# A change to a kernel

A Trainium2 kernel in raw Bass. Each change is traced through the code before it is run; then its result is given, and at the end why.

## The inputs

From the reference program:

~~~python
D_MODEL = 1024
BATCH = 1
SEQ = 1024
DEPTH = 1
DEC_BATCH = 8
DEC_SEQ = 1
PAST_LEN = 8192
PAGE_SIZE = 128
HG_DK = 64
HG_DV = 64
HG_HEADS = D_MODEL // 256
HG_KW = HG_HEADS * HG_DK
HG_WIDTH = HG_HEADS * HG_DV
HG_CHUNK = 16
MB_HEADDIM = 64
MB_HEADS = D_MODEL // 128
MB_DINNER = MB_HEADS * MB_HEADDIM
MB_GROUPS = 2
MB_DSTATE = 64
MB_CONV = 4
MB_CONV_DIM = MB_DINNER + 2 * MB_GROUPS * MB_DSTATE
MB_CHUNK = 128
RW_HEAD = 64
RW_HEADS = D_MODEL // 256
RW_WIDTH = RW_HEADS * RW_HEAD
RW_W_LORA = 32
RW_A_LORA = 32
RW_G_LORA = 64
RW_SHIFT_DIM = 3 * RW_WIDTH + RW_W_LORA + RW_A_LORA + RW_G_LORA
RW_GN_EPS = 64e-5
MIX_WIDTH = HG_WIDTH + MB_DINNER + RW_WIDTH
HG_IN = 2 * HG_KW + 2 * HG_WIDTH
MB_IN = MB_DINNER + MB_CONV_DIM + MB_HEADS
IN_DIM = HG_IN + MB_IN + RW_SHIFT_DIM
D_FF = ((8 * D_MODEL // 3 + 255) // 256) * 256
N_MOD = 6
RMS_EPS = 1e-6
kernel_name = "hymba_hgrn2_ssd_rwkv7_adaln_step"
~~~

The reference program's inputs, by name, type and shape:

~~~text
x_prompt: float32 [1, 1024, 1024]
x_sample: float32 [8, 1, 1024]
state_hgrn: float32 [1, 8, 4, 64, 64]
state_ssm: float32 [1, 8, 8, 64, 64]
state_conv: float32 [1, 8, 3, 768]
state_wkv: float32 [1, 8, 4, 64, 64]
state_shift: float32 [1, 8, 896]
c_prompt: float32 [1, 1024]
c_sample: float32 [8, 1024]
w_ada: float32 [1, 1024, 6144]
b_ada: float32 [1, 6144]
g_norm1: float32 [1, 1024]
w_in: float32 [1, 1024, 3208]
hg_lb_logits: float32 [1, 256]
hg_norm_g: float32 [1, 256]
mb_conv_w: float32 [1, 4, 768]
mb_conv_b: float32 [1, 768]
mb_dt_bias: float32 [1, 8]
mb_A_log: float32 [1, 8]
mb_D: float32 [1, 8]
mb_norm_g: float32 [1, 512]
rw_mu: float32 [1, 896]
rw_w0: float32 [1, 256]
rw_w2: float32 [1, 32, 256]
rw_a0: float32 [1, 256]
rw_a2: float32 [1, 32, 256]
rw_g2: float32 [1, 64, 256]
rw_k_k: float32 [1, 256]
rw_k_a: float32 [1, 256]
rw_r_k: float32 [1, 4, 64]
rw_ln_g: float32 [1, 256]
rw_ln_b: float32 [1, 256]
w_out: float32 [1, 1024, 1024]
g_norm2: float32 [1, 1024]
w_gate: float32 [1, 1024, 2816]
w_up: float32 [1, 1024, 2816]
w_down: float32 [1, 2816, 1024]
g_final: float32 [1024]
~~~

## The kernel

This version passes the check below. Parts that the changes do not touch are left out, as marked.

~~~python
from contextlib import ExitStack
import concourse.bass as bass
from concourse import mybir
F32 = mybir.dt.float32
F32R = mybir.dt.float32r
ALU = mybir.AluOpType
ACT = mybir.ActivationFunctionType
AX = mybir.AxisListType
P = 128
D = 1024
KT = D // P
SEQ = 1024
NS = 8
T = SEQ + NS
NCH = 3
CH = T // NCH
BLK = 128
NB = SEQ // BLK
# ... lines 19 to 22 left out
GROUPS = [[4, 4, 4, 4, 3, 3], [6, 6, 5, 5], [6, 6, 5, 5]]
GSLOTS = 8
AFTER = 2
FC0 = [0, 384, 704]
FCW = [384, 320, 328]
FB = T - FC0[1]
NORMS = [3, 4, 6, 5, 7, 8]
# ... lines 30 to 121 left out
def kernel_program(nc, ins, outs):
    (y_p, y_s, hg_p, hg_s, ssm_p, ssm_s, conv_p, conv_s, wkv_p, wkv_s, shift_p, shift_s) = outs
    (x_prompt, x_sample, state_hgrn, state_ssm, state_conv, state_wkv, state_shift, c_prompt, c_sample, w_ada, b_ada,
     g_norm1, w_in, hg_norm_g, mb_conv_w, mb_conv_b, mb_dt_bias, mb_A_log, mb_D, mb_norm_g, rw_mu, rw_w0, rw_w2, rw_a0,
     rw_a2, rw_g2, rw_k_k, rw_k_a, rw_r_k, rw_ln_g, rw_ln_b, w_out, g_norm2, w_gate, w_up, w_down, g_final) = ins
# ... lines 127 to 135 left out
    UNITS, N1 = dense_plan()
# ... lines 137 to 140 left out
    QUANTA, FIRSTQ, LASTQ = [], {}, {}
    u = 0
    while u < len(UNITS):
# ... lines 144 to 150 left out
        else:
            QUANTA += [(u, c) for c in chunks(u)]
        LASTQ[u] = len(QUANTA) - 1
        u += 1
    SPLIT = [u for u, (k, _) in enumerate(UNITS) if k != 'ada']
    SIDX = {u: i for i, u in enumerate(SPLIT)}
    QP1 = LASTQ[SPLIT[sum(u < N1 for u in SPLIT) - 1]] + 1
# ... lines 158 to 163 stand in the diff
        kind, arg = UNITS[u]
# ... lines 165 to 171 stand in the diff
    def evac_engine(q):
        kind = UNITS[QUANTA[q][0]][0]
        if kind == 'gate':
            return 'dve' if q < QJ else 'act'
        return 'dve' if kind in ('out', 'up', 'down') else 'ada' if kind == 'ada' else 'act'
    EV = {'act': [], 'dve': [], 'ada': []}
    for q, (u, _) in enumerate(QUANTA):
        if UNITS[u][0] != 'ada' or UNITS[u][1][1:] == (KT - 1, 1):
            EV[evac_engine(q)].append(q)
    EVN = {q: i + (2 if e == 'ada' else 1) for e in EV for i, q in enumerate(EV[e])}
# ... lines 182 to 185 left out
    SQN = [(3 if UNITS[QUANTA[q][0]][0] == 'out' else 6) + QUANTA[q][1] for q in SQUARED]
    SQEND = {n: max(i for i, m in enumerate(SQN) if m == n) + 1 for n in NORMS}
# ... lines 188 to 192 left out
    with ctx:
        def sem(name):
            return ctx.enter_context(nc.semaphore(name))
        lo = nc.sbuf_base
        hi = nc.sbuf_usable_end
        class Region:
            def __init__(self, base, limit):
                self.at, self.limit = -(-base // 64) * 64, limit
            def t(self, name, shape, dtype=F32, size=4):
                n = size
                for s in shape[1:]:
                    n *= s
                self.at = -(-self.at // 32) * 32
                out = nc.alloc_sbuf_tensor_at(name, shape, dtype, offset=self.at)
                self.at += n
                assert self.at <= self.limit, (name, self.at, self.limit)
                return out
        keep = Region(lo, hi)
        ident = keep.t("ident", [P, P])
        ones = keep.t("ones", [P, P])
# ... lines 213 to 215 left out
        CST = keep.t("CST", [P, 4])
        MOD = keep.t("MOD", [P, 48, 9])
# ... lines 218 to 233 left out
        h_at = keep.at
# ... lines 235 to 237 left out
        h_end = hreg.at
# ... lines 239 to 376 left out
        SSA = r2b.t("SSA", [P, FCW[0]])
        RBA = r2b.t("RBA", [P, FCW[0]])
# ... lines 379 to 404 left out
        r3 = Region(h_at, h_end)
# ... lines 406 to 409 left out
        SSB = r3.t("SSB", [P, FCW[1]])
        RBB = r3.t("RBB", [P, FCW[1]])
        SS = [t[:, 0:FCW[c]] for c, t in enumerate((SSA, SSB, SSA))]
        RB = [t[:, 0:FCW[c]] for c, t in enumerate((RBA, RBB, RBA))]
# ... lines 414 to 417 left out
        SW1 = r3.t("SW1", [P, 1024])
        STK = r3.t("STK", [NS, 1024])
        STKW = r3.t("STKW", [NS, 6 * 256])
        STOKEN = r3.t("STOKEN", [NS, 768])
        SWV = r3.t("SWV", [P, 336])
        SV1 = r3.t("SV1", [P, 128])
        SV2 = r3.t("SV2", [P, 192])
# ... lines 425 to 431 stand in the diff
        def hcols(c):
            return (HBH, HBL, slice(0, FCW[1])) if c == 1 else (HAH, HAL, slice(0, FCW[c]))
        def gcols(c, t):
            if c == 0:
                return MIXR[:, t, 0:FCW[0]], MIXR[:, 4 + t, 0:FCW[0]]
            return MIXR[:, t, 0:FCW[c]], MIXR[:, t, FC0[1]:FC0[1] + FCW[c]]
        def xtile(i):
            return (XTA, i * BLK) if i < 3 else (XTB, i * BLK - FC0[1])
# ... lines 440 to 448 left out
        BK8 = [ctx.enter_context(nc.psum_tensor(f"bank{i}", [P, 512], F32)) for i in range(8)]
        def par(name, j=0, n=1):
            return PAR[:, COL[name] + j:COL[name] + j + n]
# ... lines 452 to 461 left out
        dense_done = sem("dense_done")
        evac = {'act': sem("evac_act"), 'dve': sem("evac_dve"), 'ada': sem("evac_ada")}
# ... lines 464 to 474 left out
        t_sum = sem("t_sum")
# ... lines 476 to 479 left out
        n_tot = sem("n_tot")
        n_rs = sem("n_rs")
        n_h = sem("n_h")
# ... lines 483 to 537 left out
        pre_dma = sem("pre_dma")
        mix_hi = sem("mix_hi")
        mix_lo = sem("mix_lo")
        ga_sig = sem("ga_sig")
        ya_turned = sem("ya_turned")
# ... lines 543 to 548 stand in the diff
        dhead_loaded = sem("dhead_loaded")
        ident_built = sem("ident_built")
        cst_built = sem("cst_built")
        c_sig = sem("c_sig")
        smp_dma2 = sem("smp_dma2")
# ... lines 554 to 563 left out
        act_own = sem("act_own")
# ... lines 565 to 568 left out
            def link(ins):
                count[0] += 1
                ins.then_inc(own, 1)
                eng.wait_ge(own, count[0])
            return link
        def end_phase(eng, k, wait=True):
# ... lines 575 to 668 left out
        for item in rw_list:
# ... lines 670 to 680 left out
            if item[0] in ('rw_lin', 'rw_inv2', 'rw_lora', 'rw_inv3') and silu and (
                    item[1] >= (4 if item[0] in ('rw_lin', 'rw_lora') else 3)):
                PLAN1.append(('silu', silu.pop(0)))
        assert not silu
        fill1(len(left))
        PLAN1.append(('ev', QP1 - 1))
        PLAN1.append(('rw_final', 0))
        PLAN2 = [('pre', 0), ('hg_logits', 0), ('mb_turn', 0), ('hg_gate', 0), ('hg_levels', 0)]
        late = list(range(QP1, QP2))
        ffn = [('mixsplit', 0), ('split', n1s), ('split', n1s + 1), ('pause', 0)]
# ... lines 691 to 697 stand in the diff
            NOW[('up', (0, FIRST_F[0][g + 1] - 1))] = [('pause', 0)]
        def norm_in(n):
            return [None, ('sum', n), None, ('scaled', (n, 0)), ('scaled', (n, 1)), ('head', n), ('rest', (n, 0)),
                    ('rest', (n, 1))]
        def norm_out(n, tiles):
            return [None, ('sum', n), None, ('normed', (n, 0)), ('normed', (n, 1))] + [None] * (12 if n == 6 else 1) + [
                ('ya', (i, h)) for i in tiles for h in range(2)]
        EARLY = {('out', (1, KT - 1)): norm_in(4), ('out', (2, KT - 1)): norm_in(5),
                 ('down', (0, len(GROUPS[0]) - 1, KT - 1)): norm_out(6, range(3)),
                 ('down', (1, len(GROUPS[1]) - 1, KT - 1)): norm_out(7, range(3, 5))}
        for q in range(QP2, len(QUANTA)):
            unit = UNITS[UNITS_OF(q)]
            ffn += AT.get(unit, [])
            if unit_k(UNITS_OF(q)) == KT and q < QJ:
                ffn += [('half', (q, 0)), ('half', (q, 1))]
            else:
                ffn.append(('half', (q, None)))
            queued.append(q)
# ... lines 716 to 728 stand in the diff
            PLAN2.append(item)
            upto = n1s
            if item[0] == 'half' and item[1][1] != 0 and not joined:
                upto = SIDX[UNITS_OF(item[1][0])] + 2
            elif item[0] == 'ev' and joined:
                upto = SIDX[UNITS_OF(item[1])] + 3
            while NEXT[0] <= min(upto, len(SPLIT) - 1):
                PLAN2.append(('split', NEXT[0]))
# ... lines 737 to 796 left out
        for i in range(len(SPLIT)):
            n = NSPL1 if i < n1s or PLAN2.index(('split', i)) < joined_at else NSPL3
            slot = min(range(n), key=lambda x: slot_user.get(x, -1))
            SLOT.append(slot)
            SPREV.append(slot_user.get(slot))
            slot_user[slot] = i
        LO_BY = {}
        for arg in range(n1s):
            LO_BY[arg] = 'dve' if arg == 0 or FIRSTQ[SPLIT[arg - 1]] < q_rw_end else 'pool'
# ... lines 806 to 812 stand in the diff
        def _(sp):
            sp.dma_start(C9[0:1, 0, :], c_prompt).then_inc(c_loaded, 16)
            sp.dma_start(C9[1:9, 0, :], c_sample).then_inc(c_loaded, 16)
            for i in range(9):
                if i < NB:
                    sp.dma_start(XTOK[i][:, :], x_prompt[0, i * BLK:(i + 1) * BLK, :]).then_inc(x_first[i], 16)
                else:
                    sp.dma_start(XTOK[i][0:NS, :], x_sample[:, 0, :]).then_inc(x_first[i], 16)
            for k in range(KT):
                sp.dma_start(ADAW[k][:, :], w_ada[0, k * P:(k + 1) * P, 0:2048]).then_inc(ada_loaded[k], 16)
            for u in range(len(UNITS)):
                if u >= NRAW:
                    if UNITS[u - NRAW][0] == 'ada':
                        sp.wait_ge(dense_done, LASTQ[u - NRAW] + 1)
# ... lines 827 to 832 stand in the diff
            link = linker(pool, pool_own)
            def load_x(i, bufs):
                if i >= 11:
                    pool.wait_ge(x_turned, i - 1)
                dst = bufs[(i - 9) % 2]
                if i % 9 < NB:
# ... lines 839 to 847 left out
            g.memset(CST[:, 3:4], 1.0).then_inc(cst_built, 1)
# ... lines 849 to 872 left out
            g.tensor_copy(HMK[96:P, 5, :], ident[96:P, 96:P]).then_inc(consts_built, 1)
# ... lines 874 to 944 left out
            pool.dma_start(DTB[:, :], mb_dt_bias.broadcast_to([P, 8])).then_inc(pre_dma, 16)
            pool.dma_start(AEX[:, :], mb_A_log.broadcast_to([P, 8])).then_inc(pre_dma, 16)
# ... lines 947 to 968 left out
            pool.wait_ge(pre_dve, PRE_DVE.index('twice') + 1)
# ... lines 970 to 976 left out
            for what, arg in PLAN2:
# ... lines 978 to 1007 left out
                elif what == 'sr5':
                    pool.wait_ge(smp_dma, 3 * 16)
                    pool.dma_start(SWV[:, 0:320], rw_key.rearrange("b (h x) -> (b h) x", h=4).unsqueeze(
                        1).broadcast_to([4 * NS, 4, 320])).then_inc(smp_dma2, 16)
                    pool.dma_start(SWV[:, 320:336], rw_val.rearrange("b (x v) -> (b x) v", v=16)).then_inc(smp_dma2, 16)
                elif what == 'sh5':
# ... lines 1014 to 1016 left out
                    pool.dma_start(SV1[:, 64:128], hg_vec[3].rearrange("b (h v) -> (b h) v", h=4).unsqueeze(
                        1).broadcast_to([4 * NS, 4, 64])).then_inc(hs_dma2, 16)
                elif what == 'sr6':
                    pool.wait_ge(ms_dma, 3 * 16)
                    pool.dma_start(SV2[:, 128:160], mb_x.rearrange("b (x p) -> (b x) p", p=32)).then_inc(ms_dma2, 16)
                    for v in range(2):
                        pool.dma_start(SV2[:, 160 + v:161 + v], dts[v].rearrange("b x -> (b x)").unsqueeze(1)).then_inc(
# ... lines 1024 to 1056 left out
                elif what == 'mix_final':
                    pool.wait_ge(hg_dve, step(HG_DVE, 'out', NB - 1))
                    load_x(12, XTOK3)
                    load_x(13, XTOK3)
                    for h in range(2):
                        pool.dma_start(hg_p[0, 0].rearrange("(j h) k v -> h k j v", h=2)[h],
                                       HSH[64 * h:64 * h + 64, 4, :, :]).then_inc(out_dma, 16)
                    pool.wait_ge(fin_dve, 2)
                    for r in range(2):
# ... lines 1066 to 1083 stand in the diff
            def turn(out, in_, n):
                return nc.tensor.transpose(out, in_, ident[0:n, 0:n])
            def turn_x(i, bufs):
                b0 = 3 + 2 * (i % 2) if i < 9 else 0
# ... lines 1088 to 1102 left out
            def dense(q, half=None):
# ... lines 1104 to 1106 left out
                if PREV[q] is not None and half != 1:
                    pe.wait_ge(evac[evac_engine(PREV[q])], EVN[PREV[q]])
                if kind == 'ada':
# ... lines 1110 to 1113 left out
                    last.then_inc(dense_done, 1)
# ... lines 1115 to 1121 left out
                if kind in ('out', 'gate'):
                    ready = [mix_lo, n_lo][kind == 'gate']
                    pe.wait_ge(ready, c + 1 + (6 if kind == 'gate' else 0))
# ... lines 1125 to 1147 left out
                if half != 0:
                    last.then_inc(dense_done, 1)
            part = [None, KT]
            def piece():
# ... lines 1152 to 1157 left out
                if k == 0:
                    pe.wait_ge(evac[evac_engine(PREV[q])], EVN[PREV[q]])
# ... lines 1160 to 1166 left out
                if k == KT - 1:
                    last.then_inc(dense_done, 1)
# ... lines 1169 to 1172 left out
            def ada_turn(a_):
                pe.wait_ge(ada_out, a_ + 1)
                for t in range(4):
                    last = turn(BK8[ADB[a_]][:, t * P:(t + 1) * P], (ADT0 if a_ == 0 else ADT2)[:, t * P:(t + 1) * P], P)
                last.then_inc(ada_turned, 1)
            def chunk_sum(n):
# ... lines 1179 to 1187 stand in the diff
                if h:
                    pe.wait_ge(y_act, i + 1)
                elif i:
                    pe.wait_ge(y_dve, i)
                t, t0 = xtile(i)
                for k in range(4 * h, 4 * h + 4):
                    last = turn(BK8[7][:, (k % 4) * P:(k % 4 + 1) * P], t[:, k, t0:t0 + BLK], P)
# ... lines 1195 to 1202 left out
            for i in range(9):
                pe.wait_ge(x_scaled, i + 1)
                turn_x(i, XTOK)
                if i == 2:
                    pe.wait_ge(par_loaded, 16 * len(ROWS1 + ROWS2))
                    turn(BK8[7][:, 128:128 + NR1], PV[0:NR1, 0, :], NR1)
                    turn(BK8[7][:, 256:256 + NR2], PV[0:NR2, 1, :], NR2).then_inc(par_turned, 1)
# ... lines 1210 to 1224 left out
            def dt_proj():
                pe.wait_ge(evac['act'], EVN[LASTQ[7]])
                for i in range(9):
                    t0 = i * P if i < 8 else T - P
# ... lines 1229 to 1363 left out
            def rws0():
                pe.wait_ge(rwf_dve, step(RWF_DVE, 'clamped', NB - 1))
# ... lines 1366 to 1368 left out
            def rw_final():
                pe.wait_ge(rwp_dve, step(RWP_DVE, 'out', NB - 1))
# ... lines 1371 to 1396 left out
            def pre():
                pe.wait_ge(pre_dve, PRE_DVE.index('dta') + 1)
# ... lines 1399 to 1461 left out
            def mb(stage, b):
# ... lines 1463 to 1466 left out
                if stage == 'turn':
                    if b:
                        pe.wait_ge(mb_dve, step(MB_DVE, 'S', b - 1))
                    else:
                        pe.wait_ge(silu_m, 24)
                        pe.wait_ge(pre_dve, PRE_DVE.index('es') + 1)
                        pe.wait_ge(pre_act, PRE_ACT.index('ed') + 1)
# ... lines 1474 to 1509 left out
            def sample(what):
                S = BK8[6]
                if what in S_USERS[1:]:
                    pe.wait_ge(*S_READ[S_USERS.index(what) - 1][1])
                if what in ('sm1', 'sm2'):
                    r = int(what[2]) - 1
                    if r == 0:
                        pe.wait_ge(silu_m, 24)
                        pe.wait_ge(pre_dve, PRE_DVE.index('nabs') + 1)
# ... lines 1519 to 1572 left out
                elif what == 'sm9':
                    pe.wait_ge(*ms_at('act')('squared'))
                    for gr in range(2):
                        for t in range(2):
                            last = mm(S[:, gr * NS:(gr + 1) * NS], ones[:, :], ST4[:, 2 * gr + t, :], start=(t == 0),
                                      stop=(t == 1))
                    last.then_inc(ms_pe, 1)
            def mix_final():
                pe.wait_ge(mb_dve, step(MB_DVE, 'out', NB - 1))
                for a in range(2):
# ... lines 1583 to 1600 stand in the diff
                    pre()
                elif what == 'mm':
                    dense(arg)
                elif what == 'adt':
# ... lines 1605 to 1607 left out
                elif what == 'sum':
# ... lines 1609 to 1619 left out
                    mix_final()
                elif what == 'mark':
                    pe.drain().then_inc(phase, 1)
                elif what == 'join':
# ... lines 1624 to 1631 stand in the diff
            link = linker(act, act_own)
            loaded = [None]
            def tables(name):
                if loaded[0] != name:
                    loaded[0] = name
                    a.preload_act_table_set(name)
            LN_EXP, LN_SET = 'natural_log_exp_and_others', 'natural_log'
            GATES_SET, SILU_SET = 'sigmoid_and_others', 'silu_and_others'
            HP = [slice(0, 64), slice(64, P)]
            def split_hi(i):
# ... lines 1642 to 1644 left out
                if SPREV[i] is not None:
                    act.wait_ge(dense_done, LASTQ[SPLIT[SPREV[i]]] + 1)
                a.copy(w_split(i)[0][:, 0:nk, :], RAW[u % NRAW][:, 0:nk, :]).then_inc(w_hi, 1)
            def bring_out(q):
# ... lines 1649 to 1654 left out
                if kind == 'gate':
                    n = GATES.index(q)
                    if n >= 2:
                        act.wait_ge(evac['dve'], EVN[UPS[n - 2]])
                    tables(SILU_SET)
                    act.wait_ge(dense_done, q + 1)
                    a.activation(SGF[n % 2][:, 0:FCW[c]], bank[:, 0:FCW[c]], ACT.Silu).then_inc(evac['act'], 1)
# ... lines 1662 to 1668 left out
                act.wait_ge(dense_done, q + 1)
                if kind == 'rw':
                    a.copy(PR[:, t, 1 + c * CH:1 + (c + 1) * CH], bank[:, 0:CH]).then_inc(evac['act'], 1)
                elif kind == 'dt':
                    a.copy(DTF[:, cols], bank[0:8, 0:CH]).then_inc(evac['act'], 1)
                elif kind in ('hgg', 'z'):
                    a.copy(MIX[:, t + (2 if kind == 'z' else 0), cols], bank[:, 0:CH]).then_inc(evac['act'], 1)
                else:
                    r = STAGED.index(q)
                    a.copy(STG[r % 2][:, 3:3 + CH], bank[:, 0:CH]).then_inc(evac['act'], 1)
                    if kind == 'hg':
                        act.wait_ge(evac['act'], EVN[q])
                        act.dma_start(hgd[t, :, cols], STG[r % 2][:, 3:3 + CH]).then_inc(stg_out[r % 2], 16)
            def ada_act(g):
                q = EV['ada'][g - 1]
                act.wait_ge(dense_done, q + 1)
                a.copy(ADT2[:, :], BK8[ADB[g]][:, :]).then_inc(ada_out, 1)
            def x_half(i, dst, t0):
# ... lines 1687 to 1689 left out
                a.copy(dst[:, 0:4, t0:t0 + n], BK8[b0][:, :].rearrange("p (k t) -> p k t", k=4)[:, :, 0:n]).then_inc(
                    x_act, 1)
            def gate_scale(q):
                n = GATES.index(q)
                act.wait_ge(evac['dve'], EVN[q])
                link(a.activation(SGF[n % 2][:, :], GU[n % 2][:, :], ACT.Exp, scale=-1.0))
                link(a.activation(SGF[n % 2][:, :], SGF[n % 2][:, :], ACT.Ln, bias=1.0))
                a.activation(SGF[n % 2][:, :], SGF[n % 2][:, :], ACT.Exp, scale=-1.0).then_inc(ga_sig, 1)
            def tile_squares(q):
# ... lines 1699 to 1701 left out
                act.wait_ge(evac['dve'], EVN[q])
                if i >= 2:
                    act.wait_ge(t_sum, i - 1)
                x, cols = xcols(c)
                a.activation(SQT[i % 2][:, 0:FCW[c]], x[:, t, cols], ACT.Square).then_inc(t_sq, 1)
            def norm_scale(n):
                act.wait_ge(n_tot, NORMS.index(n) + 1)
                c = n % 3
                tables(LN_EXP)
                link(a.activation(RB[c], BK8[7][:, 0:FCW[c]], ACT.Ln, bias=CST[:, 2:3],
                                  scale=1.0 / D))
                a.activation(RB[c], RB[c], ACT.Exp, scale=-0.5).then_inc(n_rs, 1)
            def head(n):
                act.wait_ge(n_h, 6 + NORMS.index(n) + 1)
# ... lines 1716 to 1719 left out
                for k in range(KT):
                    last = a.activation(hi_[:, k, cols.start:cols.start + w], h[:, k, 0:w], ACT.Identity,
                                        bias=MOD[:, 24 + k, 0:1])
# ... lines 1723 to 1725 left out
            def gu_head(n):
                u, c = QUANTA[UPS[n]]
                t = gate_slot(*UNITS[u][1])
                act.wait_ge(evac['dve'], EVN[UPS[n]])
                a.copy(gcols(c, t)[0], GU[n % 2][:, 0:FCW[c]]).then_inc(gu_hi, 1)
            def ffn_step(what, arg):
# ... lines 1732 to 1741 left out
                elif what == 'mixsplit':
                    if arg == 0:
                        act.wait_ge(ada_turned, 3)
                    elif arg == 2:
# ... lines 1746 to 1748 left out
                        act.wait_ge(dense_done, UPS[FF // P - 1] + 1)
                    hi_, _, cols = hcols(arg)
                    a.copy(hi_[:, :, cols], MIX[:, :, FC0[arg]:FC0[arg] + FCW[arg]]).then_inc(mix_hi, 1)
# ... lines 1752 to 1757 left out
            def first_hi(c, half):
                r = slice(4 * half, 4 * half + 4)
                act.wait_ge(n_h, 2 * c + half + 1)
                a.copy(HHI[:, r, c * CH:(c + 1) * CH], H1[c % 2][:, r, :]).then_inc(n_hi, 1)
# ... lines 1762 to 1766 left out
            act.dma_start(DHEAD[:, :], mb_D.broadcast_to([P, 8])).then_inc(dhead_loaded, 16)
# ... lines 1768 to 1771 left out
            for i in range(9):
# ... lines 1773 to 1775 left out
                a.activation(RST[0:n, i:i + 1], RST[0:n, i:i + 1], ACT.Exp, scale=-0.5).then_inc(x_rs, 1)
# ... lines 1777 to 1779 left out
            a.copy(ADT0[:, :], BK8[1][:, :]).then_inc(ada_out, 1)
# ... lines 1781 to 1788 left out
            def gates(w, gt, sg=SG):
                for j in range(2):
                    a.activation(sg[:, j, 0:w], BK8[2][:, j * BLK:j * BLK + w], ACT.Sigmoid, bias=par('rw_w0', j))
                    a.activation(sg[:, 2 + j, 0:w], BK8[2][:, (2 + j) * BLK:(2 + j) * BLK + w], ACT.Sigmoid,
                                 bias=par('rw_a0', j))
                return a.copy(gt[:, :, 0:w], BK8[3][:, 0:2 * BLK].rearrange("p (j t) -> p j t", j=2)[:, :, 0:w])
            def kk_scale(last):
# ... lines 1796 to 1800 left out
                if last:
                    a.activation(SRS[:, :, :], SRS[:, :, :], ACT.Exp, scale=-0.5, bias=CST[:, 1:2]).then_inc(smp_act, 1)
# ... lines 1803 to 1807 left out
            def rw(stage, b):
# ... lines 1809 to 1833 left out
                elif stage == 'rs':
                    act.wait_ge(*F('clamped'))
                    kk_scale(b == NB - 1).then_inc(rwf_act, 1)
                elif stage == 'decay':
# ... lines 1838 to 1842 left out
                    a.activation(BM[:, :, :], BM[:, :, :], ACT.Exp).then_inc(rwf_act, 1)
# ... lines 1844 to 1848 left out
                elif stage == 'turn2':
                    act.wait_ge(*T_('vturned'))
                    a.copy(UV[:, :, :].rearrange("p c t -> p (c t)"), BK8[6][:, :]).then_inc(rw_act, 1)
                elif stage[:3] == 'inv':
                    act.wait_ge(*T_(f'P{stage[3]}'))
                    a.copy(PS[:, :, :].rearrange("p c t -> p (c t)"), BK8[4][:, 0:256]).then_inc(rw_act, 1)
                elif stage == 'fold':
                    act.wait_ge(*T_('T1'))
                    a.copy(T1S[:, :, :].rearrange("p c t -> p (c t)"), BK8[5][:, 0:256]).then_inc(rw_act, 1)
                    act.wait_ge(*T_('PT'))
                    a.copy(PTS[:, :, :].rearrange("p c t -> p (c t)"), BK8[6][:, 0:256]).then_inc(rw_act, 1)
# ... lines 1860 to 1876 left out
            def pre():
# ... lines 1878 to 1885 left out
                a.activation(AEX[:, :], AEX[:, :], ACT.Exp).then_inc(pre_act, 1)
                act.wait_ge(pre_dve, PRE_DVE.index('nabs') + 1)
                link(a.activation(DTE[:, :, :], DTN[:, :, :], ACT.Exp))
                a.activation(DTE[:, :, :], DTE[:, :, :], ACT.Ln, bias=1.0).then_inc(pre_act, 1)
                act.wait_ge(pre_dve, PRE_DVE.index('dta') + 1)
                a.activation(DTE[:, :, :], DTA[:, :, :], ACT.Exp).then_inc(pre_act, 1)
                act.wait_ge(pre_dve, PRE_DVE.index('es') + 1)
                a.activation(ES[:, :, :], ES[:, :, :], ACT.Exp)
                a.activation(ED[:, :, :].rearrange("p b h -> p (b h)"), BK8[4][:, 64:128], ACT.Exp).then_inc(pre_act, 1)
# ... lines 1895 to 1901 left out
            def hg(stage, b):
# ... lines 1903 to 1909 left out
                elif stage == 'gate':
                    act.wait_ge(hgf_dve, step(HGF_DVE, 'logf', b))
                    a.activation(HK[:, :, :], HK[:, :, :], ACT.Exp).then_inc(hgf_act, 1)
                    act.wait_ge(hgf_dve, step(HGF_DVE, 'diffs', b))
                    a.activation(HX2[b % 2][:, :, :], HBb[:, :, :], ACT.Exp)
                    a.activation(HD[:, :, :, :], HD[:, :, :, :], ACT.Exp).then_inc(hgf_act, 1)
                elif stage == 'att':
                    act.wait_ge(*T_('turned'))
                    a.copy(HVT[:, :, :].rearrange("p j t -> p (j t)"), BK8[0][:, 0:256])
                    a.copy(HKT[:, :, :].rearrange("p j t -> p (j t)"), BK8[0][:, 256:512]).then_inc(hg_act, 1)
# ... lines 1920 to 1931 left out
            def mb(stage, b):
# ... lines 1933 to 1936 left out
                if stage == 'decay':
# ... lines 1938 to 1943 left out
                    a.activation(SEG[:, :, :], SEG[:, :, :], ACT.Exp).then_inc(mb_act, 1)
# ... lines 1945 to 1949 left out
            def sample(what):
                S = BK8[6]
                if what == 'sr1':
                    tables(LN_EXP)
                    act.wait_ge(*rws_at('dve')('vectors'))
                    a.activation(SSG[:, 0:2, :], SSG[:, 0:2, :], ACT.Exp).then_inc(smp_act, 1)
# ... lines 1956 to 1959 left out
                elif what == 'sh2':
# ... lines 1961 to 1963 left out
                    a.activation(SHK[:, :, :], SHK[:, :, :], ACT.Exp).then_inc(hs_act, 1)
                elif what == 'sm1':
                    act.wait_ge(*ms_at('pe')('tok0'))
                    a.copy(STOKEN[:, 0:512], S[0:NS, :]).then_inc(ms_act, 1)
# ... lines 1968 to 1984 left out
                elif what in ('sh3', 'sh4'):
                    r = int(what[2]) - 3
                    act.wait_ge(*hs_at('pe')(f'tok{r}'))
                    a.copy(STK[:, 512 * r:512 * r + 512], S[0:NS, :]).then_inc(hs_act, 1)
                elif what == 'sr12':
                    tables(LN_EXP)
                    act.wait_ge(*rws_at('pe')('var'))
                    link(a.activation(SRSV[:, :, :], S[:, 0:2 * NS].rearrange("p (j t) -> p j t", j=2), ACT.Ln,
                                      scale=1.0 / 64, bias=CST[:, 0:1]))
                    a.activation(SRSV[:, :, :], SRSV[:, :, :], ACT.Exp, scale=-0.5).then_inc(smp_act, 1)
# ... lines 1995 to 2005 left out
            for what, arg in PLAN2:
# ... lines 2007 to 2022 left out
                elif what == 'ya':
                    i, h = arg
                    if h == 0:
                        act.wait_ge(ya_turned, 2 * i + 1)
                        if i == 0:
                            act.wait_ge(ssms_out, 32)
# ... lines 2029 to 2039 stand in the diff
        def _(dve):
            v = nc.vector
            link = linker(dve, dve_own)
            HP = [slice(0, 64), slice(64, P)]
# ... lines 2044 to 2052 left out
            def conv(q, r):
# ... lines 2054 to 2062 left out
                dve.wait_ge(evac['act'], EVN[q])
# ... lines 2064 to 2080 left out
            def bring_out(q):
# ... lines 2082 to 2090 left out
                if kind == 'gate':
# ... lines 2092 to 2094 left out
                    dve.wait_ge(dense_done, q + 1)
                    v.tensor_scalar(GU[i % 2][:, 0:w], bank[:, 0:w], -40.0, None, ALU.max).then_inc(evac['dve'], 1)
                    return
                if kind == 'up':
                    i = UPS.index(q)
                    if evac_engine(GATES[i]) == 'dve':
                        dve.wait_ge(ga_sig, i + 1)
                        link(v.tensor_tensor(GU[i % 2][:, 0:w], GU[i % 2][:, 0:w], SGF[i % 2][:, 0:w], ALU.mult))
                        dve.wait_ge(dense_done, q + 1)
# ... lines 2104 to 2106 left out
                    dve.wait_ge(dense_done, q + 1)
                    dve.wait_ge(evac['act'], EVN[GATES[i]])
# ... lines 2109 to 2112 left out
                dve.wait_ge(dense_done, q + 1)
# ... lines 2114 to 2119 left out
                v.scalar_tensor_tensor(x[:, t, c0:c0 + n], bank[:, 0:n], MOD[:, m + t, 0:1], x[:, t, c0:c0 + n],
                                       ALU.mult, ALU.add).then_inc(evac['dve'], 1)
# ... lines 2122 to 2130 left out
            def scaled(n, part):
# ... lines 2132 to 2139 left out
                dve.wait_ge(n_rs, NORMS.index(n) + 1)
# ... lines 2141 to 2148 left out
                if part:
                    last.then_inc(n_h, 1)
            def rest(n, part):
# ... lines 2152 to 2155 left out
                t0 = cols.start
# ... lines 2157 to 2171 left out
            def add_squares(upto):
                while summed[0] < upto:
# ... lines 2174 to 2177 left out
                    if SQN.index(SQN[i]) == i:
                        if SQN[i] in PREVN:
                            dve.wait_ge(n_rs, NORMS.index(PREVN[SQN[i]]) + 1)
                        ins = v.tensor_copy(ss, SQT[i % 2][:, 0:FCW[c]])
                    else:
                        dve.wait_ge(t_sum, i)
                        ins = v.tensor_tensor(ss, ss, SQT[i % 2][:, 0:FCW[c]], ALU.add)
                    ins.then_inc(t_sum, 1)
                    summed[0] += 1
            def ffn_step(what, arg):
                if what == 'split':
                    if LO_BY[arg] == 'dve':
                        split_lo(arg)
                elif what == 'ev':
                    bring_out(arg)
                    if arg in UPS:
                        gu_rest(UPS.index(arg))
                    if arg in SQUARED:
                        add_squares(SQUARED.index(arg))
                elif what == 'sum':
                    add_squares(SQEND[arg])
                elif what == 'scaled':
                    scaled(*arg)
                elif what == 'rest':
                    rest(*arg)
                elif what == 'normed':
# ... lines 2204 to 2212 stand in the diff
                elif what == 'mixsplit':
                    hi_, lo_, cols = hcols(arg)
                    dve.wait_ge(mix_hi, arg + 1)
                    v.tensor_tensor(lo_[:, :, cols], MIX[:, :, FC0[arg]:FC0[arg] + FCW[arg]], hi_[:, :, cols].bitcast(F32),
                                    ALU.subtract).then_inc(mix_lo, 1)
            def x_norm(i):
                n = BLK if i < NB else NS
# ... lines 2220 to 2227 left out
            def first_h(c, half):
                w = CH if c < 2 else CH - NS
                t0 = c * CH
# ... lines 2231 to 2240 left out
                last.then_inc(n_h, 1)
# ... lines 2242 to 2247 left out
            def modulate(g):
# ... lines 2249 to 2258 left out
                last.then_inc(evac['ada'], 1)
# ... lines 2260 to 2280 left out
            dve.wait_ge(evac['ada'], 1)
# ... lines 2282 to 2325 left out
            def rw(stage, b):
# ... lines 2327 to 2337 left out
                t0 = b * BLK
                EB, AR, BON = EB2[b % 2], AR2[b % 2], BON2[b % 2]
                MO = MIX[:, 6:8, t0:t0 + BLK]
                if stage == 'mix':
                    if b == 0:
                        dve.wait_ge(init_pool, 1)
                        dve.wait_ge(evac['act'], EVN[LASTQ[7]])
                    rw_mix(BLK, PR[:, :, 1 + t0:1 + t0 + BLK], PR[:, :, t0:t0 + BLK]).then_inc(rwf_dve, 1)
# ... lines 2346 to 2414 left out
                elif stage[:3] == 'seq':
# ... lines 2416 to 2428 left out
                    v.tensor_tensor(new, new, EB[:, :, e:e + 1].broadcast_to([P, 2, 64]), ALU.mult).then_inc(rw_dve, 1)
# ... lines 2430 to 2608 left out
            def mb(stage, b):
# ... lines 2610 to 2617 left out
                if stage == 'turn':
# ... lines 2619 to 2621 left out
                    v.tensor_tensor(XD[:, :, :], M0[:, :].rearrange("p (h x) -> p h x", h=8),
                                    DT[:, b, :].unsqueeze(2).broadcast_to([P, 8, 64]), ALU.mult).then_inc(mbf_dve, 1)
# ... lines 2624 to 2766 left out
            for what, arg in PLAN2:
# ... lines 2768 to 2786 left out
                elif what == 'ya':
                    i, h = arg
                    if h:
                        dve.wait_ge(ya_turned, 2 * i + 2)
                        if i < 2:
                            dve.wait_ge(ssms_out, 32)
# ... lines 2793 to 2803 stand in the diff
    import numpy as np
    import concourse.bacc as bacc
    from concourse.bass_utils import run_bass_kernel_spmd
    nc = bacc.Bacc("TRN2", target_bir_lowering=False, num_devices=1)
    arrays, args = {}, []
    for name in IN_NAMES:
        arr = np.ascontiguousarray(inputs[name])
        arrays[f"in_{name}"] = arr
        args.append(nc.dram_tensor(f"in_{name}", arr.shape, mybir.dt.from_np(arr.dtype), kind="ExternalInput").ap())
# ... lines 2813 to 2816 left out
~~~

## The check

Each version is built for the chip and then run in the instruction-level simulator with its race detector on. The run must end, and the outputs must be finite and agree with the reference within bounds. A version can fail by a data race, a semaphore race, a deadlock, NaN or inf, wrong values, a read of memory that it has not written, or a refusal by the build. The simulator fills memory that was never written with NaN and refuses most reads of bytes that still belong to an earlier tile.

## Change 1, to the kernel above

~~~diff
--- before.py
+++ after.py
@@ -158,6 +158,7 @@
     QP2 = LASTQ[N1 - 1] + 1
     QJ = FIRSTQ[UNITS.index(('gate', (0, sum(GROUPS[0][:AFTER]))))]
     NRAW, NSPL1, NSPL3 = 3, 2, 3
+    QY = len(QUANTA) - KT
     BANK, PREV = [], []
     last_use = {}
     for q, (u, c) in enumerate(QUANTA):
@@ -165,7 +166,7 @@
         if q < QP1:
             b = q % 2
         else:
-            b = 3 if q < QP2 else (2, 3, 7)[(q - QP2) % 3] if q < QJ else q % 6
+            b = 3 if q < QP2 else (2, 3, 7)[(q - QP2) % 3] if q < QJ else q % (6 if q < QY else 2)
         BANK.append(b)
         PREV.append(last_use.get(b) if kind != 'ada' or arg[1:] == (0, 0) else None)
         last_use[b] = q
@@ -425,7 +426,11 @@
         SO = r3.t("SO", [P, 64])
         SO2 = r3.t("SO2", [32, 64])
         SY = r3.t("SY", [P, 32])
+        YRS = r3.t("YRS", [P, 4])
         OT = [Region(sb_at + 4 * D * i, r3.limit).t(f"OT{i}", [P, D]) for i in range(2)]
+        r4 = Region(h_at, h_end)
+        DIAG = r4.t("DIAG", [P, KT, P])
+        OTL = [r4.t(f"OTL{i}", [P, D]) for i in range(4)]
         H3 = [MIX[:, :, FC0[c]:FC0[c] + FCW[c]] for c in range(NCH)]
         def xcols(c):
             return (XTA, slice(0, FCW[0])) if c == 0 else (XTB, slice(FC0[c] - FC0[1], FC0[c] - FC0[1] + FCW[c]))
@@ -543,6 +548,10 @@
         gu_hi = sem("gu_hi")
         gu_lo = sem("gu_lo")
         y_turned = sem("y_turned")
+        diag_built = sem("diag_built")
+        y_tot = sem("y_tot")
+        y_rs = sem("y_rs")
+        yl_out = sem("yl_out")
         y_act = sem("y_act")
         y_dve = sem("y_dve")
         y_out = [sem(f"y_out{i}") for i in range(2)]
@@ -691,7 +700,8 @@
         queued, later = [], []
         AT = {('gate', (0, sum(GROUPS[0][:AFTER]))): [('stop', 0)],
               ('gate', (0, FIRST_F[0][AFTER + 1] - 1)): [('stop', 0), ('mixsplit', 1)],
-              ('gate', (1, sum(GROUPS[1][:2]) + 1)): [('mixsplit', 2)]}
+              ('gate', (1, sum(GROUPS[1][:2]) + 1)): [('mixsplit', 2)],
+              ('gate', (2, sum(GROUPS[2][:2]) + 2)): [('ydiag', 0)], ('down', (2, len(GROUPS[2]) - 1, 0)): [('yrs', 0)]}
         NOW = {('out', (0, KT - 1)): [('sum', 3), ('pause', 0), ('scaled', (3, 0)), ('scaled', (3, 1)), ('head', 3),
                                       ('pause', 0), ('rest', (3, 0)), ('rest', (3, 1)), ('pause', 0)]}
         for g in range(AFTER):
@@ -716,13 +726,15 @@
             while queued and (queued[0] < q or unit in NOW):
                 done = queued.pop(0)
                 ffn.append(('ev', done))
+                if done >= QY:
+                    ffn.append(('yt', done - QY))
                 if later:
                     item = later.pop(0)
                     ffn += [item] if item else []
                 later += EARLY.get(UNITS[UNITS_OF(done)], [])
             ffn += NOW.get(unit, [])
         assert not later
-        ffn += [('ev', len(QUANTA) - 1), ('sum', 8), ('normed', (8, 0)), ('normed', (8, 1))] + [('y', i) for i in range(5, 9)]
+        ffn += [('ev', len(QUANTA) - 1), ('sum', 8), ('yt', KT - 1), ('ytot', 0)] + [('y', i) for i in range(5, 9)]
         NEXT = [n1s + 2]
         joined = []
         def emit(item):
@@ -806,7 +818,6 @@
         for at, (what, arg) in enumerate(PLAN2):
             if what == 'split':
                 LO_BY[arg] = 'pool' if at < samples_at else 'dve'
-        YB = [b for b in range(7) if b not in BANK[-2:]]
         ADB = [1] + [BANK[q] for q in EV['ada']]
         block = ctx.enter_context(nc.Block())
         @block.sync
@@ -827,6 +838,12 @@
                     else:
                         sp.wait_ge(w_lo, SIDX[u - NRAW] + 1)
                 sp.dma_start(raw_ada(u) if UNITS[u][0] == 'ada' else RAW[u % NRAW][:, 0:unit_k(u), :], weight_view(u)).then_inc(raw_loaded[u % NRAW], 16)
+            for i in range(5, 9):
+                sp.wait_ge(y_act, i + 1)
+                if i < NB:
+                    sp.dma_start(y_p[0, i * BLK:(i + 1) * BLK, 0:512], OTL[i - 5][:, 0:512]).then_inc(yl_out, 16)
+                else:
+                    sp.dma_start(y_s[:, 0, 0:512], OTL[i - 5][0:NS, 0:512]).then_inc(yl_out, 16)
         @block.gpsimd
         def _(pool):
             g = nc.gpsimd
@@ -1066,18 +1083,22 @@
                         for gr in range(2):
                             pool.dma_start(ssm_p[0, 0].rearrange("(g a r) p n -> g r p a n", g=2, a=2)[gr, r],
                                            STF[64 * r:64 * r + 64, :, 64 * gr:64 * gr + 64]).then_inc(out_dma, 16)
-            for i in range(9):
+            for i in range(5):
                 pool.wait_ge(y_act, i + 1)
                 pool.wait_ge(y_dve, i + 1)
+                pool.dma_start(y_p[0, i * BLK:(i + 1) * BLK, :], OT[i % 2][:, :]).then_inc(y_out[i % 2], 16)
+            for i in range(5, 9):
+                pool.wait_ge(y_dve, i + 1)
                 if i < NB:
-                    pool.dma_start(y_p[0, i * BLK:(i + 1) * BLK, :], OT[i % 2][:, :]).then_inc(y_out[i % 2], 16)
+                    pool.dma_start(y_p[0, i * BLK:(i + 1) * BLK, 512:D], OTL[i - 5][:, 512:D]).then_inc(yl_out, 16)
                 else:
-                    pool.dma_start(y_s[:, 0, :], OT[i % 2][0:NS, :]).then_inc(y_out[i % 2], 16)
+                    pool.dma_start(y_s[:, 0, 512:D], OTL[i - 5][0:NS, 512:D]).then_inc(yl_out, 16)
             pool.wait_ge(wkv_out, 16)
             pool.wait_ge(hgs_out, 16)
             pool.wait_ge(ssms_out, 32)
-            pool.wait_ge(y_out[0], 16 * 5)
-            pool.wait_ge(y_out[1], 16 * 4)
+            pool.wait_ge(y_out[0], 16 * 3)
+            pool.wait_ge(y_out[1], 16 * 2)
+            pool.wait_ge(yl_out, 16 * 8)
         @block.tensor
         def _(pe):
             mm = nc.tensor.matmul
@@ -1179,9 +1200,9 @@
                 c = n % 3
                 pe.wait_ge(t_sum, SQEND[n])
                 pe.wait_ge(n_rs, NORMS.index(n))
-                if n in (5, 8):
-                    pe.wait_ge(y_act, 3 if n == 5 else 5)
-                    pe.wait_ge(y_dve, 3 if n == 5 else 5)
+                if n == 5:
+                    pe.wait_ge(y_act, 3)
+                    pe.wait_ge(y_dve, 3)
                 mm(BK8[7][:, 0:FCW[c]], ones[:, :], SS[c], start=True, stop=True).then_inc(n_tot, 1)
             def y_first(i, h):
                 pe.wait_ge(n_h, 6 + NORMS.index(6 if i < 3 else 7) + 1)
@@ -1583,18 +1604,37 @@
                     last = turn(H0[:, a * P:(a + 1) * P],
                                 STt[:, 2 * a:2 * a + 2, :].rearrange("p r x -> p (r x)"), P)
                 last.then_inc(fin_pe, 1)
-            def y_last(i):
-                n = BLK if i < NB else NS
-                pe.wait_ge(n_h, 6 + NORMS.index(8) + 1)
-                if i < 7:
-                    for e in EV:
-                        pe.wait_ge(evac[e], sum(q <= len(QUANTA) - 3 for q in EV[e]))
-                else:
-                    pe.wait_ge(y_act, i - 1)
-                    pe.wait_ge(y_dve, i - 1)
-                t, t0 = xtile(i)
+            def y_turn(k):
+                pe.wait_ge(evac['dve'], EVN[QY + k])
+                if k == 0:
+                    pe.wait_ge(evac['act'], EVN[EV['act'][-1]])
+                    pe.wait_ge(diag_built, 1)
+                    pe.wait_ge(y_act, 5)
+                    pe.wait_ge(y_dve, 5)
+                for i in range(5, 8):
+                    t, t0 = xtile(i)
+                    last = mm(BK8[2 * (i - 4) + k // 4][:, (k % 4) * P:(k % 4 + 1) * P], t[:, k, t0:t0 + P], DIAG[:, k, :],
+                              start=True, stop=True)
+                if k == KT - 1:
+                    last.then_inc(y_turned, 1)
+            def y_sums():
+                B = BK8[BANK[-1]]
+                one = ones[:, 0:1]
+                n = FC0[2] - 5 * BLK
+                pe.wait_ge(t_sum, SQEND[8])
+                mm(B[0:n, 0:1], SSB[:, FCW[1] - n:FCW[1]], one, start=True, stop=True)
+                mm(B[n:P, 0:1], SSA[:, 0:P - n], one, start=True, stop=True)
+                for i in range(6, 9):
+                    t0 = i * BLK - FC0[2]
+                    last = mm(B[0:min(P, FCW[2] - t0), i - 5:i - 4], SSA[:, t0:min(t0 + P, FCW[2])], one, start=True,
+                              stop=True)
+                last.then_inc(y_tot, 1)
+            def y_samples():
+                pe.wait_ge(y_rs, 2)
+                t, t0 = xtile(8)
                 for k in range(KT):
-                    last = turn(BK8[YB[2 * (i % 2) + k // 4]][0:n, (k % 4) * P:(k % 4 + 1) * P], t[:, k, t0:t0 + n], P)
+                    last = mm(BK8[k // 4][0:NS, (k % 4) * P:(k % 4 + 1) * P], t[:, k, t0:t0 + NS], DIAG[:, k, :],
+                              start=True, stop=True)
                 last.then_inc(y_turned, 1)
             for what, arg in PLAN2:
                 if what == 'pre':
@@ -1624,8 +1664,11 @@
                     pe.wait_ge(phase, 12)
                 elif what == 'ya':
                     y_first(*arg)
-                elif what == 'y':
-                    y_last(arg)
+                elif what == 'yt':
+                    y_turn(arg)
+                elif what == 'ytot':
+                    y_sums()
+                    y_samples()
         @block.scalar
         def _(act):
             a = nc.scalar
@@ -2029,11 +2072,20 @@
                         elif i >= 2:
                             act.wait_ge(y_out[i % 2], 16 * (i // 2))
                         a.copy(OT[i % 2][:, 0:512], BK8[7][:, :]).then_inc(y_act, 1)
+                elif what == 'yrs':
+                    tables(LN_EXP)
+                elif what == 'ytot':
+                    B = BK8[BANK[-1]]
+                    act.wait_ge(y_tot, 1)
+                    for r, c in ((slice(0, P), slice(0, 3)), (slice(0, NS), slice(3, 4))):
+                        link(a.activation(YRS[r, c], B[r, c], ACT.Ln, bias=CST[r, 2:3], scale=1.0 / D))
+                        a.activation(YRS[r, c], YRS[r, c], ACT.Exp, scale=-0.5).then_inc(y_rs, 1)
                 elif what == 'y':
                     n = BLK if arg < NB else NS
-                    act.wait_ge(y_turned, arg - 4)
-                    act.wait_ge(y_out[arg % 2], 16 * (arg // 2))
-                    a.copy(OT[arg % 2][0:n, 0:512], BK8[YB[2 * (arg % 2)]][0:n, :]).then_inc(y_act, 1)
+                    act.wait_ge(y_turned, 1 if arg < NB else 2)
+                    act.wait_ge(y_rs, 1 if arg < NB else 2)
+                    a.activation(OTL[arg - 5][0:n, 0:512], BK8[2 * (arg - 4) % 8][0:n, :], ACT.Copy,
+                                 scale=YRS[0:n, arg - 5:arg - 4]).then_inc(y_act, 1)
                 else:
                     ffn_step(what, arg)
         @block.vector
@@ -2204,9 +2256,11 @@
                     n, part = arg
                     c = n % 3
                     x, cols = xcols(c)
+                    w = FCW[c] // BLK * BLK
+                    cols = slice(cols.start, cols.start + w)
                     dve.wait_ge(n_rs, NORMS.index(n) + 1)
                     for k in range(4 * part, 4 * part + 4):
-                        last = v.scalar_tensor_tensor(x[:, k, cols], x[:, k, cols], par('g_final', k), RB[c],
+                        last = v.scalar_tensor_tensor(x[:, k, cols], x[:, k, cols], par('g_final', k), RB[c][:, 0:w],
                                                       ALU.mult, ALU.mult)
                     if part:
                         last.then_inc(n_h, 1)
@@ -2793,11 +2847,17 @@
                         else:
                             dve.wait_ge(y_out[i % 2], 16 * (i // 2))
                         v.tensor_copy(OT[i % 2][:, 512:D], BK8[7][:, :]).then_inc(y_dve, 1)
+                elif what == 'ydiag':
+                    dve.wait_ge(dense_done, max(q for q, (u, c) in enumerate(QUANTA) if UNITS[u][0] == 'up' and c == 1) + 1)
+                    v.tensor_tensor(DIAG[:, :, :], ident[:, :].unsqueeze(1).broadcast_to([P, KT, P]),
+                                    par('g_final', 0, KT).unsqueeze(2).broadcast_to([P, KT, P]), ALU.mult).then_inc(
+                        diag_built, 1)
                 elif what == 'y':
                     n = BLK if arg < NB else NS
-                    dve.wait_ge(y_turned, arg - 4)
-                    dve.wait_ge(y_out[arg % 2], 16 * (arg // 2))
-                    v.tensor_copy(OT[arg % 2][0:n, 512:D], BK8[YB[2 * (arg % 2) + 1]][0:n, :]).then_inc(y_dve, 1)
+                    dve.wait_ge(y_turned, 1 if arg < NB else 2)
+                    dve.wait_ge(y_rs, 1 if arg < NB else 2)
+                    v.tensor_scalar(OTL[arg - 5][0:n, 512:D], BK8[2 * (arg - 4) % 8 + 1][0:n, :],
+                                    YRS[0:n, arg - 5:arg - 4], None, ALU.mult).then_inc(y_dve, 1)
                 else:
                     ffn_step(what, arg)
 def kernel(**inputs):
~~~

### Trace

1. The diff, in order:
   - `QY = len(QUANTA) - KT`; quanta from QY on use banks `q % 2`.
   - SBUF: `YRS` in r3; `r4` over `h_at` with `DIAG` and four `OTL` tiles.
   - Semaphores `diag_built`, `y_tot`, `y_rs`, `yl_out`.
   - Plan: `ydiag` and `yrs` items; `yt` after each of the last eight `ev`; the tail becomes `ev`, `('sum', 8)`, `('yt', 7)`, `('ytot', 0)`, then `y` 5 to 8. Both `('normed', (8, ·))` items go, as does `YB`.
   - SP sends the left halves of tiles 5 to 8; Pool sends tiles 0 to 4 and the right halves.
   - `chunk_sum` loses its waits for n = 8.
   - PE: `y_turn`, `y_sums`, `y_samples` replace `y_last`.
   - ACT: `yrs`, `ytot`, a scaled `y`. DVE: `normed` narrowed, `ydiag`, a scaled `y`.

2. Banks of the last quanta. There are eight, so q % 2 alternates banks 0 and 1, and `PREV` follows `last_use`, so each dense waits for the previous evacuation. `y_turn(k)` writes `BK8[2 * (i - 4) + k // 4]`: i = 5 gives 2 and 3, i = 6 gives 4 and 5, i = 7 gives 6 and 7. At k = 0 PE waits for the DVE evacuation of QY, for the last ACT evacuation, and for y_act and y_dve at 5. DVE evacuates in order, so older users of banks 2 to 5 have been read. Bank 7's readers for tiles 0 to 4 are covered by `y_act, 5` and `y_dve, 5`.

3. Space of r4. DIAG is 8·128·4 = 4096 bytes per partition and each OTL is 4096, so 20480 together. Does this touch SSB, which r3 allocates from the same `h_at`? Lines 406 to 409 precede SSB and are left out. `hcols(1)` shows HBH and HBL with 320 columns over KT rows: 8·320·4 = 10240 each, 20480 for two, if they stand there. That fits the DIAG write's wait on the last `up` of c = 1. The placement itself is not printed, so no fault is drawn from it.

4. `normed` narrowing. For c = 0, w = 384; for c = 1, w = 320 // 128 · 128 = 256. Tiles 3 and 4 are columns 384 to 639, the first 256 of chunk 1. The remaining 64 columns stay unscaled for tile 5, which gets g from DIAG and the row scale from YRS. In `y_sums`, n = 704 − 640 = 64: `SSB[:, 256:320]` gives rows 0 to 63 and `SSA[:, 0:64]` rows 64 to 127. Tiles 6 and 7 start at 64 and 192; tile 8 at 320 with 8 columns. The shapes match.

5. The bank used by `y_sums`, B = BANK[-1], is 0 or 1. Its wait `t_sum >= SQEND[8]` follows the last square, which ACT made after the last DVE evacuation. `y_samples` then overwrites banks 0 and 1 after `y_rs >= 2`; the Ln reads of B are linked before those increments. Ordered.

6. Output counts. y_out[0] gets tiles 0, 2, 4 (48) and y_out[1] gets tiles 1, 3 (32), matching `16 * 3` and `16 * 2`. yl_out gets eight DMAs, waited only at 128, the full total. No intermediate value is used, so the two issuing queues cannot mislead the wait.

7. New operands. `a.activation(..., ACT.Copy, scale=YRS[...])` reads PSUM and writes SBUF; the `tensor_scalar` has one PSUM input and a [P, 1] scalar. All YRS entries read are written first: columns 0 to 2 on 128 rows, column 3 on 8 rows. Legal and written.

8. The remaining `('sum', 8)`. What does it do on each engine? DVE runs `add_squares(SQEND[8])`, which is needed, because `ev` adds only up to the index of its square. PE also has `elif what == 'sum':`; its body at 1609 onward is left out. In the version before, `normed` 8 waited `n_rs >= NORMS.index(8) + 1` = 6, and `norm_scale` waits `n_tot >= 6`, raised only by `chunk_sum`, whose branch `if n in (5, 8)` shows it ran for 8. The diff changes neither dispatcher of `'sum'`. Unless that call hung on a removed `normed` or `y` item, PE still runs `chunk_sum(8)`.

9. Follow it. In the last quanta the loop pops from `queued` only quanta below q, so `yt` 0 to 6 are emitted before the tail. The tail on PE is then: `chunk_sum(8)`, `y_turn(7)`, `y_sums`, `y_samples`. `chunk_sum(8)` waits for t_sum and for n_rs at 5, then does `mm(BK8[7][:, 0:FCW[c]], ones[:, :], SS[c], start=True, stop=True)` with FCW[2] = 328. Bank 7 already holds tile 7's products for k = 4, 5, 6 in columns 0 to 383. Columns 0 to 327 are overwritten with sums of squares. No later instruction writes them again; `y` for tile 7 would send them out scaled.

10. The reader of that total. `norm_scale(8)` on ACT waits `n_tot` and runs `a.activation(RB[c], BK8[7][:, 0:FCW[c]], ACT.Ln, ...)`, if ACT's `sum` step (also left out, unchanged) calls it as before. PE meanwhile goes on to `y_turn(7)`, whose only wait is `evac['dve'] >= EVN[QY + 7]`, already met, since t_sum followed it. Its third matmul writes `BK8[7][:, 384:512]`. Does anything hold PE until ACT's Ln is done? n_rs reaches 6 only afterwards, and no printed PE line waits for 6. The `y_rs` wait comes later, in `y_samples`. So a PE write and an ACT read of bank 7, over all quadrants, are unordered. The columns differ, but the Trainium skill's PSUM page states that two engines on the same bank and quadrant collide even at disjoint columns.

11. Deadlock check. No remaining printed wait needs n_h for norm 8. SP's waits on y_act come after its weight loads, which do not depend on them. `diag_built` is raised in the DVE plan well before the last quanta. No cycle appears.

12. Weighing. The stale norm-8 total lands in a bank now holding tile 7. Two consequences follow: an unordered ACT read against a PE write in bank 7, met during the run, and overwritten values, met only at the comparison. The race detector should speak first; if it compares bytes only, the failure would be wrong values instead. The remaining doubt is the left-out dispatch of `'sum'`. The forecast is a data race on PSUM bank 7.

Verdict before the run: it fails with a data race (chance of passing: 22 in 100).

### Result

The version failed with a data race.

~~~text
PsumBankConflict: PSUM bank conflict (core 0): Activation READ(bank7) and the earlier PE WRITE(bank7) both use PSUM bank 7, partitions 0-31, and nothing orders them: the earlier instruction is PE instruction #10631 and engine Activation is only synchronized with PE instructions through #10628.
Prior Instruction I-13896 :  PE Matmult out=[dt.float32@bank7_set+384:[[512, 128], [1, 128]]] in=[dt.float32@DIAG_263_set+896:[[1024, 128], [1, 128]], dt.float32@XTB_221_set+5048:[[5184, 128], [1, 128]]] start_tensor_calc=True stop_tensor_calc=True tile_size=(128, 128) tile_position=(0, 0)  update:S[y_turned]++1
Current Instruction I-16471 : ACT Activation wait:S[n_tot]>=6 out=[dt.float32@RBA_212_set:[[384, 128], [1, 328]]] in=[dt.float32@bank7_set:[[512, 128], [1, 328]], dt.float32@CST_54_set+2:[[4, 128], [1, 1]], 0.0009765625, 0] func=ActivationFunctionType.Ln  update:S[act_own]++1
~~~

## Trying a fix

Steps 8 to 10 found this. PE #10631 is the final `y_turn(7)` matmul into bank 7 from column 384. Activation's Ln, waiting `n_tot>=6`, comes from `('sum', 8)` and is ordered only through PE #10628. Only DVE's `add_squares(SQEND[8])` should remain; hanging it on `ytot` supplies that.

~~~diff
--- before.py
+++ after.py
@@ -735,5 +735,5 @@
             ffn += NOW.get(unit, [])
         assert not later
-        ffn += [('ev', len(QUANTA) - 1), ('sum', 8), ('yt', KT - 1), ('ytot', 0)] + [('y', i) for i in range(5, 9)]
+        ffn += [('ev', len(QUANTA) - 1), ('yt', KT - 1), ('ytot', 0)] + [('y', i) for i in range(5, 9)]
         NEXT = [n1s + 2]
         joined = []
@@ -2848,4 +2848,6 @@
                             dve.wait_ge(y_out[i % 2], 16 * (i // 2))
                         v.tensor_copy(OT[i % 2][:, 512:D], BK8[7][:, :]).then_inc(y_dve, 1)
+                elif what == 'ytot':
+                    add_squares(SQEND[8])
                 elif what == 'ydiag':
                     dve.wait_ge(dense_done, max(q for q, (u, c) in enumerate(QUANTA) if UNITS[u][0] == 'up' and c == 1) + 1)
~~~

Without the `sum` item, neither the PE total nor its Ln touches bank 7, so tile 7 keeps all its products. DVE still raises `t_sum` to the count that `y_sums` waits for. The remaining risks are left-out work on ACT's `sum` step, likely only `norm_scale`, and the overlap of `OTL` with other tiles, first written after the point of failure. `n_tot` and `n_rs` stop at 5, and no printed wait then needs 6. A pass is likely. Chance of passing: 85 in 100.

The patched version stopped with an error in the simulator.

~~~text
RuntimeError: Attempt to update semaphore #224 yl_out but it's being used by a software dma
~~~

### A second try, on top of the first

The bank 7 message is gone, so the first cause held; the run now reaches a second fault that it hid. The simulator refuses an update of semaphore #224 `yl_out`, already used by a software DMA. Pool's right-half `dma_start` calls use software descriptor generation, SP's left-half calls the hardware kind, and change 1 gave both `yl_out`. A repair must separate them and still wait for every output. `x_first[5]` to `x_first[8]` are raised in printed code only by SP's initial loads, to 16, long before `y_act` reaches 6. Each can count one left half to 32, needing no further semaphore; `yl_out` then counts Pool's four. `y_out` is Pool's alone, and no other printed semaphore added by the change has this mix.

~~~diff
--- before.py
+++ after.py
@@ -842,7 +842,7 @@
                 sp.wait_ge(y_act, i + 1)
                 if i < NB:
-                    sp.dma_start(y_p[0, i * BLK:(i + 1) * BLK, 0:512], OTL[i - 5][:, 0:512]).then_inc(yl_out, 16)
+                    sp.dma_start(y_p[0, i * BLK:(i + 1) * BLK, 0:512], OTL[i - 5][:, 0:512]).then_inc(x_first[i], 16)
                 else:
-                    sp.dma_start(y_s[:, 0, 0:512], OTL[i - 5][0:NS, 0:512]).then_inc(yl_out, 16)
+                    sp.dma_start(y_s[:, 0, 0:512], OTL[i - 5][0:NS, 0:512]).then_inc(x_first[i], 16)
         @block.gpsimd
         def _(pool):
@@ -1099,5 +1099,7 @@
             pool.wait_ge(y_out[0], 16 * 3)
             pool.wait_ge(y_out[1], 16 * 2)
-            pool.wait_ge(yl_out, 16 * 8)
+            pool.wait_ge(yl_out, 16 * 4)
+            for i in range(5, 9):
+                pool.wait_ge(x_first[i], 32)
         @block.tensor
         def _(pe):
~~~

Each semaphore now has one kind of DMA. The initial waits on `x_first` need only 16, and the second increments come after `y_act` has passed 5, hence after those waits. Pool ends only at 32 on each of the four and at 64 on `yl_out`. The risks are a left-out further use of `x_first`, which could change its counts, and wrong values or a late race in the last tiles. A pass remains likelier than not. Chance of passing: 84 in 100.

The patched version passed the check.

The pass confirms that no unordered access to bank 7 and no mixed use of `yl_out` is left that the check finds; the patched version was not run on a chip. Both faults are cured, and every half is still waited for at the end: the left halves on `x_first[5]` to `x_first[8]`, the four right halves together on `yl_out`. Nothing of the change is given up except sharing one output semaphore. That `x_first` has no conflicting use, and that ACT's `sum` step did nothing else needed, rested on left-out lines. The first hunks were never seen to pass alone.

## Why change 1 failed

Two rules decide. The bank message and the Trainium skill's PSUM page give the first: two engines on one bank and quadrant must be ordered, even at disjoint columns. In the passing kernel `y_last` waited on `n_h` for norm 8, raised by `normed` after `n_rs` reached 6, and `YB` came from `range(7)`, so it never used bank 7. The change drops both protections.

On a chip (not run) an overlap would raise a collision. Also, `chunk_sum(8)` overwrites tile 7's columns 0 to 327, so the output would be wrong whatever the timing.

The simulator's refusal gives the second: a semaphore that a software DMA uses may not also be updated from elsewhere, here by SP's DMAs. Before the change Pool issued every output tile on `y_out`, so the two kinds never met on that semaphore.

The trace in hindsight. The forecast was right. Step 10 decided it: it names the third matmul of `y_turn(7)` against the Ln in `norm_scale(8)`, the printed pair.

Step 6 counts `yl_out` correctly and rightly asks for the full total, but it does not ask whether SP and Pool may share a semaphore at all. The simulator refused that sharing once the bank conflict was gone.

Steps 8 and 10 rested on the left-out `'sum'` branches of PE and ACT; the wait on `n_tot` at 6 settles that both still ran. The message, which reports a read of columns 0 to 327 against a write of columns 384 to 511, also settles step 12's doubt about a checker that compares bytes only. Step 3's placement of SSB stays unprinted.

The overwriting of columns 0 to 327 that step 9 names is gone from the patched version, which issues no norm-8 total into bank 7. No run showed that fault by itself.

To carry over. When a change drops the consumer of a result but keeps the plan item that several engines dispatch on, list what each engine still does for that item. Then check whether its PSUM bank has been given a new use that the dropped waits used to protect. When outputs are divided between SP and Pool, check also that each semaphore counts only one kind of DMA.
